# A change to a kernel

A Trainium2 kernel in raw Bass. Each change is traced through the code before it is run; then its result is given, and at the end why.

## The inputs

From the reference program:

~~~python
D_MODEL = 1024
BATCH = 1
SEQ = 256
DEPTH = 2
GROUP_WIDTH = D_MODEL // 2
D_MIX = 3 * GROUP_WIDTH
ATTN_HEADS = 4
ATTN_HEAD_DIM = GROUP_WIDTH // (2 * ATTN_HEADS)
Q_BLOCK = 128
SSD_HEAD_DIM = 64
SSD_HEADS = GROUP_WIDTH // SSD_HEAD_DIM
SSD_GROUPS = 2
SSD_STATE = 128
SSD_CONV = 4
SSD_CHUNK = 128
SSD_XBC = GROUP_WIDTH + 2 * SSD_GROUPS * SSD_STATE
SC_WIDTH = GROUP_WIDTH
SC_CONV = 3
D_FF = 2816
N_EXPERTS = 8
TOP_K = 2
D_FF_EXPERT = 3584
MOE_BLOCK = 256
EPS = 1e-6
QK_WIDTH = ATTN_HEADS * 2 * ATTN_HEAD_DIM
IN_WIDTHS = (QK_WIDTH, QK_WIDTH, ATTN_HEADS * 2 * ATTN_HEAD_DIM,
             GROUP_WIDTH, SSD_XBC, SSD_HEADS,
             SC_WIDTH, SC_WIDTH, SC_WIDTH)
IN_COLS = sum(IN_WIDTHS)
IN_SPLITS = tuple(int(v) for v in np.cumsum(IN_WIDTHS)[:-1])
kernel_name = 'hymba_style_diffattn_ssd_shortconv_moe'
~~~

The reference program's inputs, by name, type and shape:

~~~text
x: float32 [1, 256, 1024]
c: float32 [1, 1024]
w_mod: float32 [2, 1024, 6144]
b_mod: float32 [2, 6144]
norm_mix_pre: float32 [2, 1024]
norm_mix_post: float32 [2, 1024]
norm_ffn_pre: float32 [2, 1024]
norm_ffn_post: float32 [2, 1024]
w_in: float32 [2, 1024, 4616]
w_out: float32 [2, 1536, 1024]
lambda_qk: float32 [2, 4, 64]
attn_subln: float32 [2, 128]
ssd_conv_w: float32 [2, 4, 1024]
ssd_conv_b: float32 [2, 1024]
ssd_dt_bias: float32 [2, 8]
ssd_a_log: float32 [2, 8]
ssd_d: float32 [2, 8]
ssd_norm: float32 [2, 512]
sconv_w: float32 [2, 3, 512]
ffn_w1: float32 [1, 1024, 2816]
ffn_w3: float32 [1, 1024, 2816]
ffn_w2: float32 [1, 2816, 1024]
moe_router: float32 [1, 1024, 8]
moe_w1: float32 [1, 8, 1024, 3584]
moe_w3: float32 [1, 8, 1024, 3584]
moe_w2: float32 [1, 8, 3584, 1024]
~~~

## The kernel

This version passes the check below. Parts that the changes do not touch are left out, as marked.

~~~python
import math
from contextlib import ExitStack
import concourse.bass as bass
from concourse import mybir
ALU = mybir.AluOpType
ACT = mybir.ActivationFunctionType
AX = mybir.AxisListType
F32 = mybir.dt.float32
F32R = mybir.dt.float32r
I32 = mybir.dt.int32
U32 = mybir.dt.uint32
P = 128
EPS = 1e-6
NEG = -1e30
D = 1024
SEQ = 256
DEPTH = 2
GW = D // 2
HEADS = 4
HD = GW // (2 * HEADS)
SH, SP_, SG, SN = 8, 64, 2, 128
XBC = GW + 2 * SG * SN
SCONV, CCONV = 3, 4
FF = 2816
NE = 8
FE = 3584
KT = D // P
TT = SEQ // P
NM = 6 * KT
OFF = dict(q=0, k=GW, v=2 * GW, z=3 * GW, xbc=4 * GW, dt=4 * GW + XBC)
# ... lines 31 to 33 left out
SLOT = 2048
RING = 6
STAGES = 3
JSTAGES = 6
LEAD = 3
FCH = 512
NCH = FE // FCH
JOB_SLOTS = NCH * 6
EXTRA = 4
COL_RANK = [NE - 1, 0, 0, 3, 4, 5, 6, 1, 2]
COL_BIG, COL_SMALL, COL_LOOP = 1, 3, 7
NCOL = len(COL_RANK) + EXTRA
SMALL = 64
NSMALL = 4
NOTHER = NE - 2 - NSMALL
CLEARED = EXTRA + NSMALL + 1
LOOP_MIN, LOOP_MAX = 1 + NOTHER, 1 + NOTHER + EXTRA
G_SLOTS = (1 + NSMALL) * JOB_SLOTS
NQ = FF // 256
PARTS = 4
NMOD = 6 * PARTS
FIRST_MOD = 2 * PARTS
PE_MODS = {1: (0, 1), 4: (0,)}
NORM_DVE, NORM_ACT = (0, 2), (1, 3)
LAST_FIN = [(0, 2), (1, 1)]
OUTS = [("xbc", 0), ("xbc", 1), ("xbc", 2), ("xbc", 3), ("q", 0), ("k", 0), ("v", 0), ("v", 1),
        ("q", 1), ("k", 1), ("gc", 0), ("u", 0), ("gb", 0), ("gc", 1), ("u", 1), ("gb", 1),
        ("z", 0), ("z", 1)]
NOUT = len(OUTS)
TOKEN_MAJOR = ("v", "z")
WOUT_ORDER = [4, 5, 0, 1, 2, 3]
MIX_STEP = [1, 2, 3, 3, 4, 4]
NU = HEADS * TT
BESIDE = {
    0: [("dt", 0)], 2: [("cum", 0)], 5: [("tok", 0)],
    6: [("sc", 0)],
    7: [("pt", 0), ("sc", 1), ("decay", 0)],
    8: [("pv", 0), ("pt", 1), ("sc", 2)],
    9: [("pv", 1), ("pt", 2), ("sc", 3), ("ssd", 0)],
    10: [("pv", 2), ("pt", 3), ("sc", 4), ("decay", 1)],
    11: [("pv", 3), ("pt", 4), ("sc", 5)],
    12: [("pv", 4), ("pt", 5), ("sc", 6), ("ssd", 1)],
    13: [("pv", 5), ("pt", 6), ("sc", 7)],
    14: [("pv", 6), ("pt", 7)],
# ... lines 78 to 80 left out
BEHIND = {
# ... lines 82 to 97 left out
WITHIN = {0: [("ssdn", 0), ("tile", 8)], 1: [("tile", 9)], 2: [("ssdT", 0), ("tile", 10)], 3: [("tile", 11)]}
TILES = {"mix0": [(0, i) for i in range(8, 20)],
         "ffn": [(0, i) for i in range(20, 24)] + [(1, i) for i in range(15)],
         "mix1": [(1, i) for i in range(15, 24)]}
LATE = (0, 4)
SUM_AT = {0: {11: [(2, 0)], 12: [(2, 1)], 14: [(3, 0)], 15: [(3, 1)]},
          1: {7: [(3, 0)], 8: [(3, 1)], 11: [(4, 0)], 12: [(4, 1)], 16: [(5, 0), (5, 1)]}}
LATE_SUM_AT = 4
FINS = {(0, 0): (0, 2), (0, 1): (2, 4), (0, 2): (4, 5), (0, 3): (5, 6),
# ... lines 107 to 117 left out
        for (kind, half), n in zip([("w1", 0), ("w1", 1), ("w3", 0), ("w3", 1), ("w2", 0), ("w2", 1)], behind):
# ... lines 119 to 123 left out
GROUP = group()
AT = {slot: g for g, slot in enumerate(GROUP)}
LAST_C = NSMALL * NCH - 1
def steps_at(*steps):
    table = {}
    for g, step in steps:
        table.setdefault(min(g, G_SLOTS - 1), []).append(step)
    return table
def s_at(c):
    return max(AT["S", "w3", c, 1], AT["S", "w2", c - 1, 1] if c else 0)
def b_at(ch):
    return AT["B", "w3", ch, 1] + 3
def sum_at(j):
    return AT["S", "w2", NCH * j + NCH - 1, 1]
def lag(c):
    return 1 if c == LAST_C else 2
def half_order(ch):
    return (1, 0) if ch == NCH - 1 else (0, 1)
PLACES_C = 22
CS, BS = range(NSMALL * NCH), range(NCH)
GROUP_PE = steps_at(*[(AT["S", "w3", c, 1], ("sT1", c)) for c in CS], *[(s_at(c), ("sT3", c)) for c in CS], *[(s_at(NCH * j - 1), ("rows", j)) for j in range(1, NSMALL)],
# ... lines 145 to 147 left out
GROUP_ACT = steps_at((2, ("y0", 0)),
# ... lines 149 to 155 left out
GROUP_DVE = steps_at(*[(AT["S", "w3", c, 1] + lag(c), ("add", c)) for c in CS],
# ... lines 157 to 163 left out
def pe_rows(l, i):
    return PE_MODS.get(i, ()) if l == 0 else ()
def dve_rows(l, i):
    return [k for k in range(KT // PARTS) if k not in pe_rows(l, i)]
def starts(l, i):
    return not any(dve_rows(l, m) for m in range(i - i % PARTS, i))
def schedule():
    s = []
    staged = [DEPTH * (NOUT + len(WOUT_ORDER)) + 3 * NQ]
    def split(l=0):
        if staged[0]:
            staged[0] -= 1
            s.append(("split", l, 0))
    def sums(l, v):
        s.extend([("modcol", l, 2 * v), ("modcol", l, 2 * v + 1)])
    def mods(l, a, b):
        for i in range(a, b):
            if pe_rows(l, i):
                s.append(("pemod", l, i))
            if dve_rows(l, i):
                s.append(("mod", l, i))
    mods(0, 0, PARTS)
    s.append(("xn", 0, 0))
    s.append(("params", 0, 0))
    sums(0, 0)
    mods(0, PARTS, FIRST_MOD - 1)
    s.append(("pebias", 0, 0))
    mods(0, FIRST_MOD - 1, FIRST_MOD)
    s.append(("xnT", 0, 0))
    sums(0, 1)
    split()
    s.append(("modfin", 0, 0))
    for l in range(DEPTH):
        if l:
            s.append(("xn", l, 0))
            s.append(("xnT", l, 0))
        s.append(("norm", l, 0))
        tiles = TILES["mix%d" % l]
        def steps(names):
            for name, j in names:
                s.append(("mod",) + tiles[j] if name == "tile" else (name, l, j))
        for i in range(NOUT):
            if i == 0:
                for _ in range(1 if l else LEAD - 1):
                    split()
            s.append(("out", l, i))
            steps(BESIDE.get(i, []))
            split(l)
            if l == 0 and i == 0:
                s.append(("lam", 0, 0))
# ... lines 214 to 219 left out
        for n in range(len(WOUT_ORDER)):
# ... lines 221 to 227 left out
            if l == 0 and n == LATE_SUM_AT:
                sums(*LATE)
            steps(one for one in WITHIN.get(n, []) if one[0] != "tile" or l == 0)
        if l == 0:
            s.append(("modfin", l, 2))
        s.append(("post", l, 0))
        s.append(("xn", l, 1))
        s.append(("xnT", l, 1))
        s.append(("norm", l, 1))
        split(l)
# ... lines 238 to 264 left out
RMS = ["pre_mix", "ssd", "attn", "post_mix", "pre_ffn", "post_ffn"]
WIDE = ["pre_mix", "post_mix", "pre_ffn", "post_ffn"]
RMS_OF = dict(pre_mix=D, ssd=GW // SG, attn=2 * HD, post_mix=D, pre_ffn=D, post_ffn=D)
def lam_init(layer):
    return 0.8 - 0.6 * math.exp(-0.3 * layer)
def build(nc, x, c, w_mod, b_mod, norm_mix_pre, norm_mix_post, norm_ffn_pre, norm_ffn_post,
# ... lines 271 to 273 left out
    def k_rows(w, k0, nk, col, n):
        return w.rearrange("(t p) n -> p t n", p=P)[:, k0:k0 + nk, col:col + n]
    def out_slot(l, i):
        kind, half = OUTS[i]
        if kind in TOKEN_MAJOR:
            return k_rows(w_in[l], half * 4, 4, OFF[kind], 512)
        return k_rows(w_in[l], 0, KT, OFF[kind] + 256 * half, 256)
    def mod_tile(l, i):
        return k_rows(w_mod[l], KT // PARTS * (i % PARTS), KT // PARTS, D * (i // PARTS), D)
    SCHED = schedule()
# ... lines 284 to 289 left out
    ND = len(staged_src)
# ... lines 291 to 293 left out
    for name, l, i in SCHED:
        if name in ("mod", "pemod"):
            if name == "pemod" or not pe_rows(l, i):
                stream.append([mod_tile(l, i), None, None])
            (stream_of_pe if name == "pemod" else stream_of_mod).append(len(stream) - 1)
# ... lines 299 to 302 left out
    NS = len(stream)
    used_by = {n: k + 1 for k, n in enumerate(stream_of)}
    assert len(stream_of) == ND and all(n in used_by for n in range(NS - RING, NS))
    JOB = []
# ... lines 307 to 312 left out
    def slot_of(kind, ch):
        return JOB.index((kind, ch, 1))
# ... lines 315 to 317 left out
    def job_source(e, kind, ch, half):
        if kind == "w2":
            return w2_v[bass.ds(e, 1), :, ch * 4 + half * 2:ch * 4 + half * 2 + 2, :].rearrange("e p t n -> (e p) t n")
        v = w1_v if kind == "w1" else w3_v
        return v[bass.ds(e, 1), :, half * 4:half * 4 + 4, ch * FCH:(ch + 1) * FCH].rearrange("e p t n -> (e p) t n")
    with ExitStack() as ctx:
        def sb(name, shape, dt=F32, stack=ctx):
            return stack.enter_context(nc.sbuf_tensor(name, shape, dt))
        def sem(name):
            return ctx.enter_context(nc.semaphore(name))
# ... lines 328 to 330 left out
        st_hi = [sb(f"stage_hi{i}", [P, SLOT], F32R) for i in range(STAGES)]
        x_tok = sb("x_tok", [P, TT, D])
        xn = sb("xn", [P, TT, D])
        with ExitStack() as dense_in:
            h_hi = sb("h_hi", [P, KT, SEQ], F32R, dense_in)
# ... lines 336 to 347 left out
        modc = sb("modc", [P, DEPTH, NM])
# ... lines 349 to 377 left out
        rstd = sb("rstd", [P, DEPTH * len(RMS), 8])
# ... lines 379 to 384 left out
        PADX = CCONV - 1
        PADU = SCONV - 1
# ... lines 387 to 469 left out
        h_rows = nc.dram_tensor("tokens", (SEQ, D), F32, kind="Internal").ap()
        y_rows = nc.dram_tensor("moe_rows", ((NCOL + 1) * P, D), F32, kind="Internal").ap()
        ps = ctx.enter_context(nc.psum_tensor("ps", [P, 8, 512], F32))
        def pair(b):
            return ps[:, b:b + 2, :].rearrange("p b n -> p (b n)")
        def mod_bank(l, v):
            if (l, v) == LATE:
                return 6
            return 3 if l and v < FINS[1, 0][1] else 2
# ... lines 479 to 481 left out
        def whole_vector(n):
            l, v = n // 6, n % 6
            return 1 + max(k for k, (ll, i) in enumerate(mod_tiles) if (ll, i // PARTS) == (l, v))
        FIN_AT = {fin: n + 1 for n, fin in enumerate((l, i) for name, l, i in SCHED if name == "modfin")}
        PEB = 1
        SSDB = 3
        DTC, ACC, ALC, CBC = 0, 16, 32, 256
        def norm_bank(l, s, g):
            return (1, 2, 4, 5)[g] if (l, s) == (1, 0) else 4 + g
        def grow_bank(l, i):
            return 4 if i == 0 else 6 if l else 0
        LGB, RB = 2, 3
        UPB, GATEB, TPB, YB = 0, 1, 2, 4
        XB, IDXB = [3, 6], 7
        SUP, SGATE = 6, 7
        def ahead(job):
            return 0 if isinstance(job, int) else job * JOB_SLOTS + G_SLOTS
        def ahead_landed(job):
            return 0 if isinstance(job, int) else job * (16 * JOB_SLOTS // RING) + 16 * G_SLOTS // RING
        PART = SLOT // 2
        def halves(bank):
            return ps[:, bank, :].rearrange("p (k two n) -> p k n two", two=2, n=SMALL)
        def parts_of(i, job=0):
            here = 0 if isinstance(job, int) else job * (2 * JOB_SLOTS) + 2 * G_SLOTS
            return [here + (ND + 2 * i + part + 1) for part in range(2)]
        def columns(part):
            return slice(part * PART, (part + 1) * PART)
        GN, GD = NS + JOB_SLOTS, ND + JOB_SLOTS
# ... lines 510 to 515 left out
        mcol_done = sem("mcol_done")
        pe_mod_done = sem("pe_mod_done")
# ... lines 518 to 523 left out
        keep_ready = sem("keep_ready")
# ... lines 525 to 535 left out
        xn_ready = sem("xn_ready")
        xna_ready = sem("xna_ready")
# ... lines 538 to 628 left out
        def through(name, l, i):
            return staged_at[name, l, i] + 1
        def rq(l, name):
            return l * len(RMS) + RMS.index(name)
        def block_of(l, name, t):
            return TT * (len(WIDE) * l + WIDE.index(name)) + t + 1
        def col(tile, row):
            return pcol[:, tile * P + row:tile * P + row + 1]
        def cols(tile, row, n):
            return pcol[:, tile * P + row:tile * P + row + n]
        ROW_BMOD = 8
        GAIN = {"pre_mix": 0, "post_mix": 16, "pre_ffn": 32, "post_ffn": 48}
        ROW_CW = 64
        ROW_CB, ROW_SW, ROW_SN, ROW_AS = 0, 16, 40, 48
        DT_BIAS, A_LOG, D_SKIP = range(3)
        NOUT_Z = OUTS.index(("z", 1)) + 1
        NOUT_V = OUTS.index(("v", 1)) + 1
        NOUT_GB = OUTS.index(("gb", 1)) + 1
        @block.sync
        def _(sp):
            sp.dma_start(c_raw[:], c.rearrange("b (t p) -> p (b t)", p=P), allow_slow_non_contiguous=True).then_inc(c_landed, 16)
            for n, (src, _, _) in enumerate(stream):
                if n == 3:
                    sp.dma_start(x_tok[:], x.rearrange("b (t p) d -> p (b t) d", p=P)).then_inc(x_landed, 16)
                if n >= RING:
                    _, by_dve, by_tensor = stream[n - RING]
# ... lines 655 to 662 left out
            def load_expert(job, e):
                for i, (kind, ch, half) in enumerate(JOB):
                    s = (NS + i) % RING
                    sp.wait_ge(st_used, ahead(job) + (ND + i - RING + 1))
                    src = job_source(e, kind, ch, half)
                    sp.dma_start(ring[:, s, :].rearrange("p (a b) -> p a b", a=src.shape[1]),
                                 src).then_inc(landed[s], 16)
# ... lines 670 to 682 left out
            for t in range(TT):
                sp.wait_ge(x_ready, TT * (2 * DEPTH - 1) + t + 1)
                sp.dma_start(out.rearrange("b (t p) d -> p (b t) d", p=P)[:, t, :], x_tok[:, t, :]).then_inc(stored, 16)
            sp.wait_ge(stored, 16 * TT)
        @block.gpsimd
        def _(pool):
# ... lines 689 to 709 left out
            def serve_rms(l, name, n):
                r = rq(l, name)
                pool.wait_ge(ss_ready, 2 * l + (1 if name == "attn" else 2))
                nc.gpsimd.tensor_scalar(msq[:, r, 0:n], sumsq[:, r, 0:n], 1.0 / RMS_OF[name], EPS, ALU.mult, ALU.add)
                nc.gpsimd.drain()
                nc.gpsimd.tensor_tensor(rstd[:, r, 0:n], msq[:, r, 0:n], neghalf[:, 0:n],
                                        ALU.pow).then_inc(rstd_ready, 1)
            def serve_blocks(l, name):
                r = rq(l, name)
                for t in range(TT):
                    pool.wait_ge(xs_ready, block_of(l, name, t))
                    nc.gpsimd.tensor_scalar(msq[:, r, t:t + 1], sumsq[:, r, t:t + 1], 1.0 / D, EPS, ALU.mult, ALU.add)
                    nc.gpsimd.drain()
                    nc.gpsimd.tensor_tensor(rstd[:, r, t:t + 1], msq[:, r, t:t + 1], neghalf[:, 0:1],
                                            ALU.pow).then_inc(xr_ready, 1)
            cleared = [(k * P, P) for k in [0] + list(range(COL_LOOP + NOTHER, NCOL + 1))]
            cleared += [((COL_SMALL + j + 1) * P + SMALL, P - SMALL) for j in range(NSMALL - 1)]
            assert len(cleared) == CLEARED
            def clear_rows():
                pool.wait_ge(xnT_ready, 4 * 2)
                nc.gpsimd.memset(xn[:, 0, :], 0.0)
                nc.gpsimd.drain()
                for row, n in cleared:
                    pool.dma_start(y_rows[row:row + n, :], xn[0:n, 0, :]).then_inc(rows_cleared, 16)
            pool.wait_ge(c_ready, 1)
            for name, l, i in SCHED:
                if name == "xn":
                    serve_blocks(l, ("pre_mix", "pre_ffn")[i])
                    if (l, i) == (0, 1):
# ... lines 739 to 753 left out
            def fetch():
                pool.indirect_dma_start(xg[:], None, h_rows[:, :], bass.IndirectOffsetOnAxis(ap=xidx[:, 0:1], axis=0)
                                        ).then_inc(xg_landed, 16)
# ... lines 757 to 794 left out
        def _(act):
# ... lines 796 to 814 left out
            def narrow_loads():
                for l in range(DEPTH):
                    act.dma_start(wdt[:, l], k_rows(w_in[l], 0, KT, OFF["dt"], SH)).then_inc(wdt_landed[l], 16)
                act.dma_start(wrt[:], k_rows(moe_router[0], 0, KT, 0, NE)).then_inc(wrt_landed, 16)
            act.wait_ge(consts, 1)
            nc.scalar.copy(ident_r[:], ident[:])
            nc.scalar.copy(mask_r[:], maskT[:]).then_inc(keep_ready, 1)
            def squares(l, name, parts, scratch):
                r = rq(l, name)
                for i, a in enumerate(parts):
                    if i and i % len(scratch) == 0:
                        nc.scalar.drain()
                    nc.scalar.activation(scratch[i % len(scratch)], a, ACT.Square, accum_out=sumsq[:, r, i:i + 1])
                nc.scalar.drain().then_inc(ss_ready, 1)
            def square_block(l, name, t, a, squared=xn):
                nc.scalar.activation(squared[:, t, :], a, ACT.Square, accum_out=sumsq[:, rq(l, name), t:t + 1])
                nc.scalar.drain().then_inc(xs_ready, 1)
            def copy_projection(l, i):
# ... lines 833 to 839 left out
                if kind == "z":
                    nc.scalar.activation(sz[:], ps[:, 0:TT, :], ACT.Silu).then_inc(proj_out, 2)
                    return
                two = slice(2 * half, 2 * half + 2)
                dst = {"xbc": convT, "q": qT, "k": kT, "gc": gcT, "gb": gbT, "u": uT[:, :, PADU:]}[kind][:, two, :]
                nc.scalar.copy(dst, ps[:, i % 2, :].rearrange("p (j n) -> p j n", j=2)).then_inc(proj_out, 1)
            n_split = 0
            n_mix = 0
            for name, l, i in SCHED:
# ... lines 849 to 851 left out
                    if k >= STAGES:
                        act.wait_ge(st_used, k - STAGES + 1)
                    nc.scalar.copy(st_hi[k % STAGES][:], ring[:, n % RING, :]).then_inc(hi_ready, 1)
                    n_split += 1
                    if n_split == 1:
                        narrow_loads()
                elif name == "lam":
                    act.wait_ge(pars, 1)
                    nc.scalar.activation(aexp[:], small[:, A_LOG, :], ACT.Exp)
                    act.wait_ge(lam_s, 1)
                    nc.scalar.activation(lame[:], lams[:], ACT.Exp).then_inc(lam_e, 1)
                elif name == "xn":
                    for t in range(TT):
                        if l or i:
                            act.wait_ge(x_ready, TT * (2 * l + i - 1) + t + 1)
                        elif t == 0:
                            act.wait_ge(x_landed, 16)
                        square_block(l, ("pre_mix", "pre_ffn")[i], t, x_tok[:, t, :])
                    for t in range(TT):
                        name = ("pre_mix", "pre_ffn")[i]
                        act.wait_ge(xr_ready, block_of(l, name, t))
                        nc.scalar.activation(xn[:, t, D // 2:], x_tok[:, t, D // 2:], ACT.Copy,
                                             scale=rstd[:, rq(l, name), t:t + 1])
                        nc.scalar.drain().then_inc(xna_ready, 1)
                elif name == "norm":
                    n = 2 * l + i
                    act.wait_ge(mod_ready, FIN_AT[(l, 0) if i == 0 else LAST_FIN[l]])
                    for m in range(2):
                        g = NORM_ACT[m]
                        act.wait_ge(xnT_ready, 4 * n + g + 1)
                        for j in range(2):
                            kt = 2 * g + j
                            nc.scalar.activation(hT[:, kt, :], ps[:, norm_bank(l, i, g), j * SEQ:(j + 1) * SEQ], ACT.Identity,
                                                 scale=acol[:, l, i, kt:kt + 1],
                                                 bias=modc[:, l, 3 * KT * i + kt:3 * KT * i + kt + 1])
                        nc.scalar.drain().then_inc(hTa_ready, 1)
                        if n == 3:
                            continue
                        for g in (2 * m, 2 * m + 1):
                            if g in NORM_DVE:
                                act.wait_ge(hT_ready, 2 * n + m + 1)
                            nc.scalar.copy(h_hi[:, 2 * g:2 * g + 2, :], hT[:, 2 * g:2 * g + 2, :]).then_inc(hh_ready, 1)
                elif name == "out":
                    copy_projection(l, i)
# ... lines 896 to 929 left out
                elif name == "exp":
                    n = P * (i % TT + 1)
                    act.wait_ge(sm_ready, NU * l + i + 1)
                    for m in range(2):
                        nc.scalar.activation(e_sb[:, i % 2, m, 0:n], s_sb[:, i % 2, m, 0:n], ACT.Exp,
                                             bias=nb[:, i % 2, m:m + 1], scale=-1.0,
                                             accum_out=es[:, i % 2, m:m + 1])
                    nc.scalar.drain().then_inc(e_ready, 1)
# ... lines 938 to 941 left out
                elif name == "pv_out":
                    h, t = i // TT, i % TT
                    r = rq(l, "attn")
                    act.wait_ge(pv_done, NU * l + i + 1)
                    o = ps[:, 7, 256:384]
                    nc.scalar.activation(o_tok[:, t, h * P:(h + 1) * P], o, ACT.Identity, scale=er[:, i % 2, 0:1])
                    nc.scalar.activation(cacc[:, 1, 0:P], o, ACT.Square, scale=er[:, i % 2, 0:1],
                                         accum_out=sumsq[:, r, t * HEADS + h:t * HEADS + h + 1])
                    nc.scalar.drain().then_inc(pv_out, 1)
                elif name == "att_ss":
                    nc.scalar.drain().then_inc(ss_ready, 1)
                elif name == "attmix":
                    act.wait_ge(attT, l + 1)
                    for t in range(TT):
                        nc.scalar.activation(att_hi[:, :, t * P:(t + 1) * P],
                                             ps[:, 6 + t, :].rearrange("p (h n) -> p h n", h=HEADS),
                                             ACT.Identity, scale=subc[:, l:l + 1]).then_inc(mixh_ready, 1)
                elif name == "ssdT":
                    act.wait_ge(ssdT, l + 1)
                    for j in range(4):
                        last = nc.scalar.activation(h_hi[:, 4 + j, :], pair(4)[:, j * SEQ:(j + 1) * SEQ], ACT.Identity,
                                                    scale=col(2, ROW_SN + 4 * l + j))
                        if j % 2:
                            last.then_inc(mixh_ready, 1)
# ... lines 966 to 989 left out
            def gathered_hi(job, banks=XB):
                for g in range(2):
                    act.wait_ge(xt_done, job * 2 + (g + 1))
                    nc.scalar.copy(xe_hi[:, 4 * g:4 * g + 4, :],
                                   ps[:, banks[g], :].rearrange("p (k n) -> p k n", k=4)).then_inc(xh_ready, 1)
            def gathered_small(n, bank):
                act.wait_ge(gx_done, n)
                nc.scalar.copy(sx[:, :, 0:SMALL], ps[:, bank, :].rearrange("p (k n) -> p k n", k=KT)).then_inc(gx_hi, 1)
            def gathered_big(n, x_hi):
                for g in range(2):
                    act.wait_ge(gx_done, n + g)
                    nc.scalar.copy(x_hi[:, 4 * g:4 * g + 4, :],
                                   ps[:, XB[g], :].rearrange("p (k n) -> p k n", k=4)).then_inc(gx_hi, 1)
            def split_of(job, i):
                n = NS + i
                act.wait_ge(landed[n % RING], ahead_landed(job) + 16 * (n // RING + 1))
                act.wait_ge(st_used, ahead(job) + (ND + i - JSTAGES + 1))
                for part in map(columns, range(2)):
                    nc.scalar.copy(jst_hi[i % JSTAGES][:, part], ring[:, n % RING, part]).then_inc(hi_ready, 1)
# ... lines 1009 to 1022 left out
                def split(i):
                    split_of(job, i)
                def silu(ch):
                    act.wait_ge(st_used, ahead(job) + (ND + slot_of("w1", ch) + 1))
                    if ch:
                        act.wait_ge(m_ac, job * NCH + ch)
                    nc.scalar.activation(m_silu[:], ps[:, UPB, :], ACT.Silu).then_inc(m_sl, 1)
                def transposed(ch):
                    act.wait_ge(m_tp, job * NCH + (ch + 1))
                    nc.scalar.copy(a_hi[:, ch % 2], ps[:, TPB, :].rearrange("p (k n) -> p k n", k=4)).then_inc(m_th, 1)
# ... lines 1033 to 1130 left out
        def _(dve):
            nc.vector.memset(praw[:], 0.0).then_inc(zeroed, 1)
            def per_head(a):
                return a.unsqueeze(2).to_broadcast([P, SH, SP_])
            def heads(a):
                return a.rearrange("p (h n) -> p h n", h=SH)
            def raw(a):
                return a.bitcast(F32)
            def norm(l, s):
                n = 2 * l + s
                for m, g in enumerate(NORM_DVE):
                    dve.wait_ge(xnT_ready, 4 * n + g + 1)
                    for j in range(2):
                        kt = 2 * g + j
                        nc.vector.tensor_scalar(hT[:, kt, :], ps[:, norm_bank(l, s, g), j * SEQ:(j + 1) * SEQ],
                                                acol[:, l, s, kt:kt + 1], modc[:, l, 3 * KT * s + kt:3 * KT * s + kt + 1],
                                                ALU.mult, ALU.add)
                    nc.vector.drain().then_inc(hT_ready, 1)
                if (l, s) == (1, 1):
                    return
                for g in range(4):
                    k = slice(2 * g, 2 * g + 2)
                    dve.wait_ge(hh_ready, 4 * n + g + 1)
                    nc.vector.tensor_tensor(h_lo[:, k, :], hT[:, k, :], raw(h_hi[:, k, :]), ALU.subtract).then_inc(hl_ready, 1)
            def normalised(l, s):
                name = ("pre_mix", "pre_ffn")[s]
                r = rq(l, name)
                for t in range(TT):
                    dve.wait_ge(xr_ready, block_of(l, name, t))
                    half = slice(0, D // 2)
                    nc.vector.tensor_scalar(xn[:, t, half], x_tok[:, t, half], rstd[:, r, t:t + 1], None, ALU.mult)
                    nc.vector.drain().then_inc(xn_ready, 1)
            def gated(t, part, gate):
                nc.vector.tensor_tensor(xn[:, t, :], part, gate[:], ALU.mult)
                nc.vector.drain()
            def added(l, name, t):
                dve.wait_ge(xr_ready, block_of(l, name, t))
                nc.vector.scalar_tensor_tensor(out=x_tok[:, t, :], in0=xn[:, t, :], scalar=rstd[:, rq(l, name), t:t + 1],
                                               in1=x_tok[:, t, :], op0=ALU.mult, op1=ALU.add)
                nc.vector.drain().then_inc(x_ready, 1)
            def post_norm(l, s):
                name = ("post_mix", "post_ffn")[s]
                dve.wait_ge(grow_ready, 2 * l + s + 1)
                for t in range(TT):
                    dve.wait_ge(xs_ready, block_of(l, name, t))
                    gated(t, pair(4 * s + 2 * t), gate_ffn if s else gate_row)
                    added(l, name, t)
            n_split = n_macc = 0
            dve.wait_ge(c_ready, 1)
            for name, l, i in SCHED:
# ... lines 1181 to 1188 left out
                elif name == "mod":
# ... lines 1190 to 1196 left out
                    for k in dve_rows(l, i):
                        kt = KT // PARTS * (i % PARTS) + k
                        if k != dve_rows(l, i)[0] or not starts(l, i):
                            nc.vector.drain()
                            nc.vector.scalar_tensor_tensor(out=acc, in0=w[:, k, :], scalar=c_act[:, kt:kt + 1], in1=acc,
                                                           op0=ALU.mult, op1=ALU.add)
                        else:
                            nc.vector.tensor_scalar(acc, w[:, k, :], c_act[:, kt:kt + 1], None, ALU.mult)
                    nc.vector.drain().then_inc(macc_ready, 1)
                    n_macc += 1
                elif name == "modfin":
                    first, end = FINS[l, i]
                    a, b = KT * first, KT * end
                    dve.wait_ge(mcol_done, 12 * l + 2 * end)
                    bias = modc[:, 0, a:b] if (l, i) == (0, 0) else cols(0, ROW_BMOD + NM * l + a, b - a)
                    nc.vector.tensor_tensor(modc[:, l, a:b], ps[:, mod_bank(l, first), a:b], bias, ALU.add)
                    nc.vector.drain()
                    for s, (pre, post) in enumerate((("pre_mix", "post_mix"), ("pre_ffn", "post_ffn"))):
                        o = 3 * KT * s
                        if a <= o + KT < b:
                            nc.vector.scalar_tensor_tensor(out=acol[:, l, s], in0=modc[:, l, o + KT:o + 2 * KT], scalar=1.0,
                                                           in1=cols(1, GAIN[pre] + KT * l, KT), op0=ALU.add, op1=ALU.mult)
                        if a <= o + 2 * KT < b:
                            nc.vector.tensor_tensor(gcol[:, l, s], modc[:, l, o + 2 * KT:o + 3 * KT],
                                                    cols(1, GAIN[post] + KT * l, KT), ALU.mult)
                    nc.vector.drain().then_inc(mod_ready, 1)
                elif name == "xn":
                    normalised(l, i)
                elif name == "norm":
                    norm(l, i)
                elif name == "params":
                    dve.wait_ge(parT, 1)
                    nc.vector.tensor_copy(pcol[:], ps[:, SSDB, 0:3 * P])
                    nc.vector.drain().then_inc(pars, 1)
                elif name == "pebias":
                    dve.wait_ge(pe_mod_done, len(PE_MODS))
                    nc.vector.tensor_tensor(modc[:, 0, 0:2 * KT], ps[:, PEB, 0:2 * KT],
                                            cols(0, ROW_BMOD, 2 * KT), ALU.add)
                elif name == "lam":
                    nc.vector.tensor_tensor(lamp[:], lamq[:, :, 0::2, :], lamq[:, :, 1::2, :], ALU.mult)
                    nc.vector.drain()
                    nc.vector.tensor_reduce(lams[:], lamp[:], AX.X, ALU.add).then_inc(lam_s, 1)
                    dve.wait_ge(lam_e, 1)
                    nc.vector.tensor_tensor(nlam[:], lame[:, :, 1], lame[:, :, 0], ALU.subtract)
                    nc.vector.drain()
                    for ll in range(DEPTH):
                        nc.vector.tensor_scalar(nlam[:, ll:ll + 1], nlam[:, ll:ll + 1], -lam_init(ll), None, ALU.add)
                        nc.vector.tensor_scalar(subc[:, ll:ll + 1], col(2, ROW_AS + ll), 1.0 - lam_init(ll), None, ALU.mult)
                    nc.vector.drain()
                elif name == "conv":
                    dve.wait_ge(proj_out, NOUT * l + i + 1)
                    if i == 0:
                        nc.vector.memset(xbcT[:, :, 0:PADX], 0.0)
                        nc.vector.drain()
                    if 4 * l + i > 0:
                        dve.wait_ge(conv_done, 4 * l + i)
                    for k in range(CCONV):
                        for j in range(2):
                            ct = 2 * i + j
                            w = col(1, ROW_CW + 8 * CCONV * l + 8 * k + ct)
# ... lines 1257 to 1333 left out
                elif name == "ssdn":
                    r = rq(l, "ssd")
                    dve.wait_ge(rstd_ready, 2 * l + 2)
                    for t in range(TT):
                        rs = rstd[:, r, t * SG:(t + 1) * SG].unsqueeze(2).to_broadcast([P, SG, 256])
                        yv = ytok[:, t, :].rearrange("p (g n) -> p g n", g=SG)
                        nc.vector.tensor_tensor(yv, yv, rs, ALU.mult)
                    nc.vector.drain().then_inc(vn_ready, 1)
                elif name == "sconv":
                    two = slice(2 * i, 2 * i + 2)
                    dve.wait_ge(proj_out, NOUT * l + OUTS.index(("gb", i)) + 1)
                    nc.vector.memset(uT[:, two, 0:PADU], 0.0)
# ... lines 1346 to 1358 left out
                elif name == "sconv_split":
                    two = slice(2 * i, 2 * i + 2)
                    dve.wait_ge(mixh_ready, 6 * l + i + 1)
                    nc.vector.tensor_tensor(sc_lo[:, two, :], gbT[:, two, :], raw(sc_hi[:, two, :]),
# ... lines 1363 to 1392 left out
                elif name == "attnorm":
                    r = rq(l, "attn")
                    dve.wait_ge(rstd_ready, 2 * l + 1)
                    for t in range(TT):
# ... lines 1397 to 1430 left out
            def split_of(job, i):
                n = NS + i
                for part, count in zip(map(columns, range(2)), parts_of(i, job)):
                    dve.wait_ge(hi_ready, count)
                    nc.vector.tensor_tensor(ring_lo[:, n % RING, part], ring[:, n % RING, part],
                                            raw(jst_hi[i % JSTAGES][:, part]), ALU.subtract).then_inc(lo_ready, 1)
            def select(table, column, places=posj):
                for t in range(TT):
                    one = lambda a: a[:, t, bass.ds(column, 1)]
                    nc.vector.tensor_scalar(sel[:, t, :], iota[:], one(places), one(table), ALU.is_equal, ALU.mult)
                nc.vector.drain().then_inc(sel_ready, 1)
            def places(job):
                dve.wait_ge(pos_ready, job)
                nc.vector.tensor_copy(xidx[:], ps[:, IDXB, 0:1]).then_inc(xidx_ready, 1)
            def gathered_lo(job, banks=XB):
                for g in range(2):
                    dve.wait_ge(xh_ready, job * 2 + (g + 1))
                    nc.vector.tensor_tensor(xe_lo[:, 4 * g:4 * g + 4, :],
                                            ps[:, banks[g], :].rearrange("p (k n) -> p k n", k=4),
                                            raw(xe_hi[:, 4 * g:4 * g + 4, :]), ALU.subtract).then_inc(xl_ready, 1)
            def gathered_small(n, bank):
                dve.wait_ge(gx_hi, n)
                nc.vector.tensor_tensor(sx[:, :, SMALL:], ps[:, bank, :].rearrange("p (k n) -> p k n", k=KT),
                                        raw(sx[:, :, 0:SMALL]), ALU.subtract).then_inc(gx_lo, 1)
            def gathered_big(n, x_hi, x_lo):
                for g in range(2):
                    dve.wait_ge(gx_hi, n + g)
                    nc.vector.tensor_tensor(x_lo[:, 4 * g:4 * g + 4, :],
                                            ps[:, XB[g], :].rearrange("p (k n) -> p k n", k=4),
                                            raw(x_hi[:, 4 * g:4 * g + 4, :]), ALU.subtract).then_inc(gx_lo, 1)
# ... lines 1461 to 1532 left out
            def by_column(table, by_expert):
                nc.vector.memset(table[:, :, NCOL:], 0.0)
                for t in range(TT):
                    nc.vector.tensor_tensor(pick[:, t], by_expert[:, t, :].unsqueeze(1).to_broadcast([P, NCOL, NE]),
                                            ohk[:], ALU.mult)
                nc.vector.drain()
                nc.vector.tensor_reduce(table[:, :, 0:NCOL], pick[:], AX.X, ALU.add)
                nc.vector.drain()
            def places_by_column():
                by_column(mskj, msk)
                by_column(posj, pose)
                nc.vector.tensor_tensor(posj[:, :, 0:NCOL], posj[:, :, 0:NCOL],
                                        shift[:].unsqueeze(1).to_broadcast([P, TT, NCOL]), ALU.subtract)
                nc.vector.drain().then_inc(tables, 1)
# ... lines 1547 to 1597 left out
                def split(i):
                    split_of(job, i)
                def product(ch):
                    dve.wait_ge(m_sl, job * NCH + (ch + 1))
                    dve.wait_ge(st_used, ahead(job) + (ND + slot_of("w3", ch) + 1))
                    nc.vector.tensor_tensor(m_act[:, ch % 2, :], m_silu[:], ps[:, GATEB, :], ALU.mult).then_inc(m_ac, 1)
                def transposed(ch):
                    dve.wait_ge(m_th, job * NCH + (ch + 1))
                    nc.vector.tensor_tensor(a_lo[:, ch % 2], ps[:, TPB, :].rearrange("p (k n) -> p k n", k=4), raw(a_hi[:, ch % 2]),
                                            ALU.subtract).then_inc(m_tl, 1)
# ... lines 1608 to 1717 left out
            def to_tokens(t):
                dve.wait_ge(back_done, t + 1)
                nc.vector.tensor_tensor(y_moe[:, t, :], pair(2 * t), y_moe[:, t, :], ALU.add)
                nc.vector.drain().then_inc(ysub_done, 1)
# ... lines 1722 to 1729 left out
        def _(pe):
            used = [0]
            def weights(l, name, i):
                k = used[0]
                used[0] += 1
                pe.wait_ge(lo_ready, k + 1)
                a = staged_src[k].shape[1]
                return [s.rearrange("p (a b) -> p a b", a=a)
                        for s in (st_hi[k % STAGES][:], ring_lo[:, stream_of[k] % RING, :])]
            mm = nc.tensor.matmul
            def product(dst, left, right, start, stop):
                (lh, ll), (rh, rl) = left, right
                mm(dst, lh, rh, start=start, stop=False)
                mm(dst, lh, rl, start=False, stop=False)
                return mm(dst, ll, rh, start=False, stop=stop)
            def first_product(n, dst, wh, wl):
                for k in range(KT):
                    if k % 2 == 0:
                        pe.wait_ge(hh_ready, 4 * n + k // 2 + 1)
                    mm(dst, wh[:, k, 0:P], h_hi[:, k, :], start=(k == 0), stop=False)
                    mm(dst, wl[:, k, 0:P], h_hi[:, k, :], start=False, stop=False)
                for k in range(KT):
                    if k % 2 == 0:
                        pe.wait_ge(hl_ready, 4 * n + k // 2 + 1)
                    mm(dst, wh[:, k, 0:P], h_lo[:, k, :], start=False, stop=(k == KT - 1))
            pe.wait_ge(consts, 1)
            pe.wait_ge(zeroed, 1)
            def mix_parts(tile, t):
                s = slice(t * P, (t + 1) * P)
                if tile < 4:
                    return att_hi[:, tile, s], att_lo[:, tile, s]
                if tile >= 8:
                    return sc_hi[:, tile - 8, s], sc_lo[:, tile - 8, s]
                return h_hi[:, tile, s], h_lo[:, tile, s]
            def blocks_last(by_block):
                pairs = [(t, k) for k in range(2) for t in range(TT)]
                return sorted(pairs) if by_block else pairs
            def keep_busy(bank, n):
                for _ in range(n):
                    mm(ps[:, bank, :], ident_r[:], mask_r[:].unsqueeze(1).to_broadcast([P, 4, P]), start=True, stop=True)
            n_pemod = 0
            for name, l, i in SCHED:
# ... lines 1772 to 1794 left out
                        last = mm(ps[:, mod_bank(l, v), KT * v + j:KT * v + j + 1],
                                  macc[(6 * l + v) % 2][:, j * P:(j + 1) * P], ones[:, 0:1], start=True, stop=True)
                    last.then_inc(mcol_done, 1)
                elif name == "params":
                    pe.wait_ge(par_landed, 14 * 16)
                    for j in range(3):
                        last = nc.tensor.transpose(ps[:, SSDB, j * P:(j + 1) * P], praw[:, j, :], ident[:])
                    last.then_inc(parT, 1)
                elif name == "xnT":
                    n = 2 * l + i
                    if i == 1:
                        pe.wait_ge(grow_ready, 4 if l else 1)
                    elif l:
                        pe.wait_ge(grow_ready, 2)
                    for t in range(TT):
                        if n:
                            if n == 2:
                                pe.wait_ge(mod_ready, FIN_AT[1, 0])
                            keep_busy(0 if t or n == 2 else 7, 4 if t else 18)
                        for g in range(4):
                            if g % 2 == 0:
                                pe.wait_ge((xn_ready, xna_ready)[g // 2], TT * n + t + 1)
                            for j in range(2):
                                kt = 2 * g + j
                                last = nc.tensor.transpose(
                                    ps[:, norm_bank(l, i, g), j * SEQ + t * P:j * SEQ + (t + 1) * P],
                                    xn[:, t, kt * P:(kt + 1) * P], ident[:])
                            if t == TT - 1:
                                last.then_inc(xnT_ready, 1)
                    if n == 0:
                        pe.wait_ge(keep_ready, 1)
                        keep_busy(0, 7)
                elif name == "norm":
                    n = 2 * l + i
                    if n < 3:
                        keep_busy(0 if n == 2 else 1, (5, 2, 2)[n])
                elif name == "out":
                    kind, half = OUTS[i]
                    n = NOUT * l + i
                    if kind in TOKEN_MAJOR:
                        if half == 0 and n:
                            pe.wait_ge(proj_out, n)
                        wh, wl = weights(l, name, i)
                        for t in range(TT):
                            for k in range(4):
                                kt = 4 * half + k
                                s = slice(t * P, (t + 1) * P)
                                last = product(ps[:, t, :], (h_hi[:, kt, s], h_lo[:, kt, s]), (wh[:, k, :], wl[:, k, :]),
                                               kt == 0, kt == KT - 1)
                        last.then_inc(st_used, 1)
                    else:
                        if n >= 2:
                            pe.wait_ge(proj_out, n - 1)
                        wh, wl = weights(l, name, i)
                        for j in range(2):
                            if i == 0 and j == 0:
                                first_product(2 * l, ps[:, 0, 0:SEQ], wh, wl)
                                continue
                            s = slice(j * P, (j + 1) * P)
                            for k in range(KT):
                                last = product(ps[:, i % 2, j * SEQ:(j + 1) * SEQ], (wh[:, k, s], wl[:, k, s]),
# ... lines 1856 to 1894 left out
                elif name == "ssd":
# ... lines 1896 to 1899 left out
                    for g in range(SG):
                        w = slice(g * 256, (g + 1) * 256)
                        if i == 0:
                            last = mm(ps[:, 5, w], b_tok[:, g, :], xdte[:, w], start=True, stop=True)
# ... lines 1904 to 1913 left out
                elif name == "sc":
# ... lines 1915 to 1920 left out
                    for m in range(2):
                        o = slice(m * HD, (m + 1) * HD)
                        if m:
                            nc.tensor.drain()
# ... lines 1925 to 1962 left out
                elif name == "wout":
# ... lines 1964 to 1969 left out
                    for t, k in sorted(blocks_last(True), reverse=True) if i == 0 else blocks_last(i == 5):
                        if i == 0 and (t, k) == (0, 1):
                            pe.wait_ge(proj_out, NOUT * (l + 1))
                        for half in range(2):
                            s = slice(half * 512, (half + 1) * 512)
                            last = product(ps[:, 2 * t + half, :], mix_parts(2 * r + k, t), (wh[:, k, s], wl[:, k, s]),
                                           i == 0 and k == 1, i == 5 and k == 1)
# ... lines 1977 to 1979 left out
                elif name in ("up", "gate"):
# ... lines 1981 to 1984 left out
                    for j in range(2):
                        if i == 0 and b == 0 and j == 0:
                            first_product(2 * l + 1, ps[:, 0, 0:SEQ], wh, wl)
                            continue
                        s = slice(j * P, (j + 1) * P)
                        for k in range(KT):
                            last = product(ps[:, b, j * SEQ:(j + 1) * SEQ], (wh[:, k, s], wl[:, k, s]),
# ... lines 1992 to 2012 left out
            def to_tokens(g):
                for k in range(4):
                    last = nc.tensor.transpose(ps[:, 4 + g % 2, k * P:(k + 1) * P],
                                               hT[:, (g % 2) * 4 + k, (g // 2) * P:(g // 2 + 1) * P], ident[:])
                last.then_inc(htok_done, 1)
# ... lines 2018 to 2028 left out
            def places(job):
                pe.wait_ge(sel_ready, job + 1)
                for t in range(TT):
                    last = mm(ps[:, IDXB, 0:1], sel[:, t, :], tok_id[:, t:t + 1], start=(t == 0), stop=(t == TT - 1))
                last.then_inc(pos_ready, 1)
            def gather_small(j, bank):
                for kt in range(KT):
                    for t in range(TT):
                        last = mm(ps[:, bank, kt * SMALL:(kt + 1) * SMALL], h_tok[:, t, kt * P:(kt + 1) * P],
                                  gsel[:, G_SMALL + j, t, 0:SMALL], start=(t == 0), stop=(t == TT - 1))
                last.then_inc(gx_done, 1)
            def gather_big(j):
                for g in range(2):
                    for k in range(4):
                        kt = 4 * g + k
                        for t in range(TT):
                            last = mm(ps[:, XB[g], k * P:(k + 1) * P], h_tok[:, t, kt * P:(kt + 1) * P], gsel[:, j, t, :],
                                      start=(t == 0), stop=(t == TT - 1))
                    last.then_inc(gx_done, 1)
            def gather(job, banks=XB):
                pe.wait_ge(xg_landed, job * 16)
                for g in range(2):
                    for k in range(4):
                        kt = 4 * g + k
                        last = nc.tensor.transpose(ps[:, banks[g], k * P:(k + 1) * P], xg[:, kt * P:(kt + 1) * P], ident[:])
                    last.then_inc(xt_done, 1)
# ... lines 2055 to 2063 left out
            def both(bank, left, rh, rl, start, stop):
                if not stop:
                    mm(ps[:, bank, :], left, rh, start=start, stop=False)
                last = mm(ps[0:SMALL, bank, :], left[:, 0:SMALL], rl, start=False, stop=False)
                return mm(ps[:, bank, :], left, rh, start=False, stop=True) if stop else last
            def expert(job, first=False):
                slot = [0]
                def job_weights(kind):
                    i = slot[0]
                    assert JOB[i][0] == kind
                    slot[0] += 1
                    a = 2 if kind == "w2" else 4
                    return [s.rearrange("p (a b) -> p a b", a=a)
                            for s in (jst_hi[i % JSTAGES][:], ring_lo[:, (NS + i) % RING, :])], parts_of(i, job)
                def transpose(ch):
                    pe.wait_ge(m_ac, job * NCH + (ch + 1))
                    for k in range(4):
                        last = nc.tensor.transpose(ps[:, TPB, k * P:(k + 1) * P], m_act[:, ch % 2, k * P:(k + 1) * P], ident[:])
                    last.then_inc(m_tp, 1)
# ... lines 2083 to 2238 left out
_INS = ["x", "c", "w_mod", "b_mod", "norm_mix_pre", "norm_mix_post", "norm_ffn_pre", "norm_ffn_post",
# ... lines 2240 to 2242 left out
_OUTS = [((1, SEQ, D), "float32")]
def kernel(**inputs):
# ... lines 2245 to 2250 left out
    for name in _INS:
        a = _np.ascontiguousarray(inputs[name])
        arrays[f"in_{name}_dram"] = a
        args.append(nc.dram_tensor(f"in_{name}_dram", a.shape, _mybir.dt.from_np(a.dtype), kind="ExternalInput").ap())
    for i, (shape, dtype) in enumerate(_OUTS):
        dt = _mybir.dt.from_np(_np.dtype(dtype))
        args.append(nc.dram_tensor(f"out_{i}_dram", shape, dt, kind="ExternalOutput").ap())
# ... lines 2258 to 2261 left out
~~~

## The check

Each version is built for the chip and then run in the instruction-level simulator with its race detector on. The run must end, and the outputs must be finite and agree with the reference within bounds. A version can fail by a data race, a semaphore race, a deadlock, NaN or inf, wrong values, a read of memory that it has not written, or a refusal by the build. The simulator fills memory that was never written with NaN and refuses most reads of bytes that still belong to an earlier tile.

## Change 1, to the kernel above

~~~diff
--- before.py
+++ after.py
@@ -53,7 +53,7 @@
 PARTS = 4
 NMOD = 6 * PARTS
 FIRST_MOD = 2 * PARTS
-PE_MODS = {1: (0, 1), 4: (0,)}
+PE_MODS = {1: (0, 1), 4: (0, 1)}
 NORM_DVE, NORM_ACT = (0, 2), (1, 3)
 LAST_FIN = [(0, 2), (1, 1)]
 OUTS = [("xbc", 0), ("xbc", 1), ("xbc", 2), ("xbc", 3), ("q", 0), ("k", 0), ("v", 0), ("v", 1),
@@ -184,12 +184,12 @@
                 s.append(("mod", l, i))
     mods(0, 0, PARTS)
     s.append(("xn", 0, 0))
+    s.append(("xnT", 0, 0))
     s.append(("params", 0, 0))
     sums(0, 0)
     mods(0, PARTS, FIRST_MOD - 1)
+    mods(0, FIRST_MOD - 1, FIRST_MOD)
     s.append(("pebias", 0, 0))
-    mods(0, FIRST_MOD - 1, FIRST_MOD)
-    s.append(("xnT", 0, 0))
     sums(0, 1)
     split()
     s.append(("modfin", 0, 0))
@@ -870,8 +870,8 @@
                     for t in range(TT):
                         name = ("pre_mix", "pre_ffn")[i]
                         act.wait_ge(xr_ready, block_of(l, name, t))
-                        nc.scalar.activation(xn[:, t, D // 2:], x_tok[:, t, D // 2:], ACT.Copy,
-                                             scale=rstd[:, rq(l, name), t:t + 1])
+                        half = slice(D // 2 if l or i else 0, D)
+                        nc.scalar.activation(xn[:, t, half], x_tok[:, t, half], ACT.Copy, scale=rstd[:, rq(l, name), t:t + 1])
                         nc.scalar.drain().then_inc(xna_ready, 1)
                 elif name == "norm":
                     n = 2 * l + i
@@ -1221,7 +1221,8 @@
                                                     cols(1, GAIN[post] + KT * l, KT), ALU.mult)
                     nc.vector.drain().then_inc(mod_ready, 1)
                 elif name == "xn":
-                    normalised(l, i)
+                    if l or i:
+                        normalised(l, i)
                 elif name == "norm":
                     norm(l, i)
                 elif name == "params":
@@ -1813,7 +1814,10 @@
                             keep_busy(0 if t or n == 2 else 7, 4 if t else 18)
                         for g in range(4):
                             if g % 2 == 0:
-                                pe.wait_ge((xn_ready, xna_ready)[g // 2], TT * n + t + 1)
+                                if n and g == 0:
+                                    pe.wait_ge(xn_ready, TT * (n - 1) + t + 1)
+                                else:
+                                    pe.wait_ge(xna_ready, TT * n + t + 1)
                             for j in range(2):
                                 kt = 2 * g + j
                                 last = nc.tensor.transpose(
@@ -1821,13 +1825,10 @@
                                     xn[:, t, kt * P:(kt + 1) * P], ident[:])
                             if t == TT - 1:
                                 last.then_inc(xnT_ready, 1)
-                    if n == 0:
-                        pe.wait_ge(keep_ready, 1)
-                        keep_busy(0, 7)
                 elif name == "norm":
                     n = 2 * l + i
                     if n < 3:
-                        keep_busy(0 if n == 2 else 1, (5, 2, 2)[n])
+                        keep_busy(1 if n == 1 else 0, (8, 2, 2)[n])
                 elif name == "out":
                     kind, half = OUTS[i]
                     n = NOUT * l + i
~~~

### Trace

1. Hunks in order.
   - `PE_MODS`: tile 4 of layer 0 gives both rows to TensorE. Touches `pe_rows`, `dve_rows`, `starts`, PSUM bank `PEB` = 1, `macc`, and the stream.
   - `schedule`: `xnT` moves ahead of `params`. `pebias` moves behind the last `mods`, so it now stands before `sums(0, 1)`, `split`, `modfin`.
   - ScalarE `xn`: for n = 0 writes all 1024 columns of `xn`.
   - VectorE `xn`: skipped for n = 0, so `xn_ready` gets two fewer increments.
   - TensorE `xnT`: new wait values. The `keep_ready` wait and `keep_busy(0, 7)` go.
   - TensorE `norm`: n = 0 uses bank 0, 8 times, instead of bank 1, 5 times.

2. Tile 4. `KT // PARTS` = 2, so rows are 0 and 1 and `dve_rows(0, 4)` = []. `mods` emits only `pemod` for it. It is the form tile 1 already has: one stream entry, released by TensorE. For tile 5, `starts(0, 5)` inspects m = 4 only, finds no rows, and returns True. So VectorE begins with `tensor_scalar(acc, ...)`, which initialises `acc` instead of adding to unwritten memory. Tiles 6 and 7 then accumulate. Rows of vector 1 are kt 0, 1 from TensorE and 2 to 7 from VectorE, which is complete. `mod_tiles` and the `pemod` body are left out; `whole_vector` takes the largest index present, tile 7 for v = 1. `len(PE_MODS)` stays 2, matching two `pemod` entries.

3. Semaphore values in `xnT`. VectorE increments `xn_ready` twice for each of n = 1, 2, 3. TensorE asks `TT * (n - 1) + t + 1`: n = 1 gives 1, 2; n = 2 gives 3, 4; n = 3 gives 5, 6. These match. For n = 0 both g = 0 and g = 2 wait `xna_ready` at 1 and 2. For n > 0, g = 2 waits `TT * n + t + 1`, 3 to 8, matching ScalarE's increments. Counts close.

4. Contents of `xn` for n = 0. The new ScalarE `half` is `slice(0, 1024)`, the scale is `rstd[:, r, t:t + 1]` after `xr_ready`, and the drain carries `xna_ready`. `square_block` used the same `xn` as scratch, but its own drain precedes the scaling. Both operands are SBUF fp32, legal for ScalarE. The whole block is written before TensorE transposes it.

5. Does the earlier `xnT` cause a cycle or a bank conflict? TensorE waits on ScalarE, which needs `x_landed` (sent at stream entry 3) and GpSimd's `xr_ready`; GpSimd needs `xs_ready` from ScalarE. None needs `params` or `modcol`. Only five tiles or fewer are needed before x arrives, within `RING` = 6. Banks written are 4 to 7, whereas `params` uses 3, `modcol` 2 and `pebias` 1. No cycle and no clash shown.

6. With `keep_ready` no longer awaited, are `ident_r` and `mask_r` written when n = 0 reaches `keep_busy(0, 8)`? ScalarE copies both before the schedule loop. It later issues `nc.scalar.drain().then_inc(xna_ready, 1)`, and TensorE has passed that wait. The Trainium skill says a drain waits until the engine is idle, so the copies are complete. This closes.

7. Bank choice. `keep_busy` in bank 1 would now meet the VectorE read in `pebias`, because `modcol` waits only for accumulation that precedes it. The change uses bank 0, unread at this point in the printed code. Bank 1 is next written by `out` 1, after `out` 0 has waited `hh_ready`. ScalarE produced that after `mod_ready`, issued by a VectorE drain behind `pebias`. That closes. `out` 0 then overwrites bank 0 on the same engine with `start=(k == 0)`.

8. The order of VectorE around `pebias` needs attention. It writes:
   `nc.vector.tensor_tensor(modc[:, 0, 0:2 * KT], ps[:, PEB, 0:2 * KT], ...)`
   with neither a drain nor a semaphore increment. `modfin` (0, 0) has first, end = 0, 2, so a, b = 0, 16, and its `bias = modc[:, 0, a:b]` reads exactly those 16 columns. It also writes them. What stands between the two now?

9. Before the change, `mod` of tile 7 stood between them. `starts(0, 7)` is False, so its first row issued `nc.vector.drain()`, and another drain carried `macc_ready`. Those completed the `pebias` write. Now tile 7 precedes `pebias`. After it come `modcol` twice (TensorE work), one `split`, and `modfin`. `modfin`'s first drain stands after its `tensor_tensor` has already read `modc`.

10. Could a semaphore supply the order? `dve.wait_ge(mcol_done, 4)` depends on TensorE, which for v = 1 depends on the `macc_ready` of tile 7, issued before `pebias`. `split` waits for ScalarE's `hi_ready`, whose chain is landing and copy. Neither follows completion of `pebias`, which increments nothing. The VectorE `split` body is left out; the printed sibling `split_of` is a wait and a subtract with `lo_ready`, without a drain. Nothing printed awaits that subtract before `modfin` either.

11. Does queue order suffice? The Trainium skill warns that VectorE's automatic pipeline flush does not make a same-engine read-after-write safe, and that such a dependency needs a semaphore or similar separation. It also reports that one intervening VectorE op removed the stale read on hardware. So `split` may hide the fault in values, but it does not establish completion for a race detector. The kernel's own dependent pairs, such as `lamp` to `lams`, or `modc` to `acol`, place an explicit drain between them. The suspicion stays open as an unordered write and read of `modc[:, 0, 0:16]`, plus a write after write on the same bytes.

12. Remaining places. `pebias` reads `pcol`, which `params` drained, and waits both `pe_mod_done` increments before bank 1. Later `normalised` calls retain their `xr_ready` waits. VectorE's first later overwrite of `xn` still follows its `xnT_ready` waits. No second fault appears.

13. Forecast: counts, banks and the dropped `keep_ready` wait hold. The move of `pebias` behind tile 7 took away the drains that ordered its `modc` write before `modfin` reads it. This holds on every schedule unless the omitted `split` branch drains, so a data race on `modc` is the expected first failure, likely with correct values underneath.

Verdict before the run: it fails with a data race (chance of passing: 24 in 100).

### Result

The version failed with a data race.

~~~text
RaceCondition: Single-core race (core 0)
READ(modc) without proper synchronization with prior op WRITE(modc) which is DVE instruction #15, but this READ is only synchronized with DVE instructions through #14.
Prior Instruction I-4578 : DVE TensorTensor wait:S[pe_mod_done]>=2 out=[dt.float32@modc_set:[[96, 128], [1, 16]]] in=[dt.float32@ps_set+512:[[4096, 128], [1, 16]], dt.float32@pcol_set+8:[[384, 128], [1, 16]]] op=AluOpType.add 
Current Instruction I-4582 : DVE TensorTensor wait:S[mcol_done]>=4 out=[dt.float32@modc_set:[[96, 128], [1, 16]]] in=[dt.float32@ps_set+1024:[[4096, 128], [1, 16]], dt.float32@modc_set:[[96, 128], [1, 16]]] op=AluOpType.add 
~~~

## Trying a fix

Steps 8 to 10 found this fault. The WRITE is I-4578, the `pebias` add, DVE instruction #15; the READ is I-4582, the `modfin` add, ordered only through #14 because its wait `mcol_done` >= 4 follows nothing after `pebias`. A drain directly behind the write supplies completion.

~~~diff
--- before.py
+++ after.py
@@ -1234,4 +1234,5 @@
                     nc.vector.tensor_tensor(modc[:, 0, 0:2 * KT], ps[:, PEB, 0:2 * KT],
                                             cols(0, ROW_BMOD, 2 * KT), ALU.add)
+                    nc.vector.drain()
                 elif name == "lam":
                     nc.vector.tensor_tensor(lamp[:], lamq[:, :, 0::2, :], lamq[:, :, 1::2, :], ALU.mult)
~~~

The drain completes the `pebias` write before `modfin` reads or rewrites the same 16 columns of `modc`, so the reported pair and the write after write both close. It adds no semaphore increment and no wait, so no count moves and no cycle can form. The remaining risk is a second fault that the first one hid, such as the earlier `xnT`, the bank 0 fillers or left-out lines that rest on the old order. Chance of passing: 85 in 100.

The patched version passed the check.

The pass confirms that one drain behind the `pebias` add orders the reported pair; the patched version was not run on a chip. It cures the fault and keeps every line of the change. A drain at the head of `modfin`, before its add, would likely serve too, but no run tried it. No fault hidden behind the first one showed.

## Why change 1 failed

The rule is that a VectorE write must be ordered complete, by a drain or by a wait on a semaphore that descends from it, before a later VectorE instruction reads the same bytes; the Trainium skill's VectorE page says that the automatic flush does not make a same-engine read-after-write safe. Before the change, the drains of tile 7 stood between `pebias` and `modfin` and supplied it. Whether a chip would return stale columns is unclear: a `split` is scheduled between the two, and its VectorE body is left out.

The trace in hindsight. The forecast of a data race was right, and steps 8 to 10 decided it. The message settles the doubt kept in steps 10 and 13: whatever the omitted VectorE `split` body contains, it did not order the pair for the checker. Step 10 rested partly on that omitted body and used `split_of` as a stand-in. The pass of the patched version agrees with the closings of steps 2 to 7.

To carry over. When a change moves a VectorE write past other work on that engine, check whether a drain inside the work it passed was what completed the write before its next VectorE reader, and whether the reader's own semaphore wait descends from that write.
